# A change to a kernel

A Trainium2 kernel in raw Bass. Each change is traced through the code before it is run; then its result is given, and at the end why.

## The inputs

From the reference program:

~~~python
D_MODEL = 1024
BATCH = 1
SEQ = 256
DEPTH = 2
MEM_LEN = 256
MIX_WIDTH = D_MODEL
HG_WIDTH = MIX_WIDTH // 2
HG_HEADS = 4
HG_DK = HG_WIDTH // HG_HEADS
HG_DV = HG_WIDTH // HG_HEADS
HG_CHUNK = 64
ATT_WIDTH = MIX_WIDTH - HG_WIDTH
ATT_HEADS = 8
ATT_DH = ATT_WIDTH // ATT_HEADS
DILATED_PATTERNS = ((128, 1), (512, 4), (2048, 16))
ROPE_THETA = 10000.0
X_HEADS = 4
X_DH = D_MODEL // X_HEADS
N_GROUPS = 4
EXPERTS_PER_GROUP = 4
N_EXPERTS = N_GROUPS * EXPERTS_PER_GROUP
TOP_K_IN_GROUP = 2
EXPERT_FF = 512
NORM_EPS = 1e-6
IN_PROJ_WIDTH = 4 * HG_WIDTH + 3 * ATT_WIDTH
IN_SPLITS = (HG_WIDTH, 2 * HG_WIDTH, 3 * HG_WIDTH, 4 * HG_WIDTH,
             4 * HG_WIDTH + ATT_WIDTH, 4 * HG_WIDTH + 2 * ATT_WIDTH)
kernel_name = 'hybrid_hgrn2_dilated_attn_hmoe'
F32 = jnp.float32
_drawn_inputs = setup_inputs
def setup_inputs(seed: int = 0) -> dict:
    key = jax.random.key(seed)
    ks = jax.random.split(key, 24)
    def w(k, shape, fan_in):
        return jax.random.normal(k, shape, F32) * (fan_in ** -0.5)
    def gain(k, shape):
        return 1.0 + 0.02 * jax.random.normal(k, shape, F32)
    return {
        'x': jax.random.normal(ks[0], (BATCH, SEQ, D_MODEL), F32),
        'mem': jax.random.normal(ks[1], (BATCH, MEM_LEN, D_MODEL), F32),
        'positions': (jnp.arange(SEQ, dtype=jnp.int32)[None, :]
                      + jax.random.randint(ks[2], (BATCH, 1), 0, 4096, dtype=jnp.int32)),
        'norm_mix': gain(ks[3], (DEPTH, D_MODEL)),
        'w_in': w(ks[4], (DEPTH, D_MODEL, IN_PROJ_WIDTH), D_MODEL),
        'hg_lower_bounds': 1.0 + 0.1 * jax.random.normal(ks[5], (DEPTH, HG_WIDTH), F32),
        'hg_out_norm': gain(ks[6], (DEPTH, HG_WIDTH)),
        'w_out': w(ks[7], (DEPTH, MIX_WIDTH, D_MODEL), MIX_WIDTH),
        'norm_cross': gain(ks[8], (DEPTH, D_MODEL)),
        'norm_mem': gain(ks[9], (DEPTH, D_MODEL)),
        'wq_x': w(ks[10], (DEPTH, D_MODEL, D_MODEL), D_MODEL),
        'wkv_x': w(ks[11], (DEPTH, D_MODEL, 2 * D_MODEL), D_MODEL),
        'wo_x': w(ks[12], (DEPTH, D_MODEL, D_MODEL), D_MODEL),
        'norm_ffn': gain(ks[13], (DEPTH, D_MODEL)),
        'w_router_group': w(ks[14], (DEPTH, D_MODEL, N_GROUPS), D_MODEL),
        'w_router_expert': w(ks[15], (DEPTH, D_MODEL, N_EXPERTS), D_MODEL),
        'w_gate': w(ks[16], (DEPTH, N_EXPERTS, D_MODEL, EXPERT_FF), D_MODEL),
        'w_up': w(ks[17], (DEPTH, N_EXPERTS, D_MODEL, EXPERT_FF), D_MODEL),
        'w_down': w(ks[18], (DEPTH, N_EXPERTS, EXPERT_FF, D_MODEL), EXPERT_FF),
        'norm_final': gain(ks[19], (D_MODEL,)),
    }
def setup_inputs(seed=0):
    import zlib
    import numpy as np
    out = dict(_drawn_inputs(seed))
    spreads = {}
    factors = {'norm_cross': 4.041, 'norm_mem': 3.051, 'norm_final': 2.844}
    for name, (base, spread) in spreads.items():
        noise = np.random.default_rng([zlib.crc32(name.encode()), seed]).standard_normal(out[name].shape)
        drawn = base * np.exp(spread * noise) if base else spread * noise
        out[name] = __import__('jax').numpy.asarray(drawn.astype(out[name].dtype))
    for name, factor in factors.items():
        out[name] = (out[name] * factor).astype(out[name].dtype)
    return out
~~~

## The kernel

This version passes the check below. Parts that the changes do not touch are left out, as marked.

~~~python
from contextlib import ExitStack
import numpy as np
import concourse.bass as bass
from concourse import mybir
P = 128
ALU = mybir.AluOpType
ACT = mybir.ActivationFunctionType
F32 = mybir.dt.float32
I32 = mybir.dt.int32
BF16 = mybir.dt.bfloat16
AX = mybir.AxisListType.X
D = 1024
C = D // P
T = 256
M = T // P
DEPTH = 2
HG_HEADS = 4
ATT_HEADS = 8
# ... lines 19 to 25 left out
NEG = -1.0e30
# ... lines 27 to 34 left out
def job_list():
    quarters = [(m, c) for m in range(M) for c in range(2)]
    jobs = [(f"kv{j}", "A") for j in range(8)]
    jobs += [(f"t1_{m}{c}", "D") for m, c in quarters]
    jobs += [(f"{name}{k}", "A") for name in ("hf", "hq") for k in range(2)]
    jobs += [("hi0", "A")]
    for j, (name, who) in enumerate(BETWEEN):
        jobs += [(name, who)] + [(f"lev{j}_{m}", "D") for m in range(M)]
    jobs += [("hg1", "D")] + [(f"{name}{m}", "A") for name in ("qT", "kT") for m in range(M)]
    jobs += [("cross", "D")]
    jobs += [(f"s{k}", "D") for k in range(6)]
    jobs += [(f"hp{m}", "D") for m in range(M)]
# ... lines 47 to 60 stand in the diff
NAMES = [n for n, _ in JOBS]
NJ = len(JOBS)
# ... lines 63 to 65 left out
LAST_USE = {"hf": "hf1", "hq": "hq1", "hi": "hi1", "aq": "aq1", "ak": "ak1", "av": "av1", "hg": "hg1",
            "k0": "kv1", "k1": "kv3", "v0": "kv5", "v1": "kv7", "o0": "wo01", "o1": "wo11",
            "q0": "qx1", "q1": "qx3", "p0": "ox01", "p1": "ox11", "router": "rt"}
# ... lines 69 to 71 left out
CAP = 64
ROUTED_JOBS = 12
DENSE_JOBS = 20
DENSE_LINKS = 12
ROUTED_LINKS = 5
class Chain:
    def __init__(self, eng, sem, base=0):
        self.eng, self.sem, self.base, self.n = eng, sem, base, 0
    def link(self, ins):
# ... lines 81 to 87 stand in the diff
        def sb(name, shape, dt=F32):
            return ctx.enter_context(nc.sbuf_tensor(name, shape, dt))
        def sem(name):
            return ctx.enter_context(nc.semaphore(name))
        ring = sb("ring", [P, SLOTS, 4096])
        x = sb("x", [P, M, D])
        xs = sb("xs", [P, M, D])
        hT = sb("hT", [P, C, T])
        memT = sb("memT", [P, C, T])
# ... lines 97 to 101 left out
        S = sb("S", [P, M, HG_HEADS, P])
        PT = sb("PT", [P, 3, ATT_HEADS, P])
# ... lines 104 to 106 left out
        lev = sb("lev", [P, 8, P])
        bias0 = sb("bias0", [P, P])
        bias10 = sb("bias10", [P, P])
        cnt = sb("cnt", [P, 2, P])
        ident = sb("ident", [P, P])
        columns = sb("columns", [P, P], BF16)
        gains = sb("gains", [P, DEPTH, 40])
# ... lines 114 to 116 left out
        sm = sb("sm", [P, 112])
        wsm = sb("wsm", [P, 242])
        early = PT[:, 2, 6:8, :].rearrange("p a t -> p (a t)")
        gates = sb("gates", [P, M, N_EXPERTS])
        before = sb("before", [P, P], BF16)
        ones = sb("ones", [P, P], BF16)
# ... lines 123 to 127 left out
        E = work[:, :, :].rearrange("p a b -> p (a b)")
# ... lines 129 to 132 left out
        ss = sm[:, 0:2]
        rstd = sm[:, 2:4]
# ... lines 135 to 137 left out
        rden = sm[:, 36:52].rearrange("p (m h) -> p m h", m=M)
        xmx = sm[:, 52:60].rearrange("p (m h) -> p m h", m=M)
        xden = sm[:, 60:68].rearrange("p (m h) -> p m h", m=M)
        xrd = sm[:, 68:76].rearrange("p (m h) -> p m h", m=M)
        expo = sm[:, 76:84]
        mss = sm[:, 84:86]
        mrs = sm[:, 86:88]
        msq = sm[:, 88:96]
        posf = sm[:, 96:98]
# ... lines 147 to 153 stand in the diff
        ident_done = sem("ident_done")
        mem_sq, mem_rstd, mem_scaled, mem_tr, mem_kept = (sem(n) for n in ("mem_sq", "mem_rstd", "mem_scaled", "mem_tr", "mem_kept"))
# ... lines 156 to 160 left out
        empt = {"A": sem("emptied_by_scalar"), "D": sem("emptied_by_vector")}
        sq_done = sem("sq_done")
        rstd_done = sem("rstd_done")
        normed = sem("normed")
# ... lines 165 to 170 left out
        memg_done = sem("memg_done")
# ... lines 172 to 184 left out
        def per_layer(name):
            return [sem(f"{name}{l}") for l in range(DEPTH)]
# ... lines 187 to 206 left out
        def wait_emptied(eng, L, name):
            who = EMPTIER[name]
            eng.wait_ge(empt[who], L * EMPTIED[who] + NTH[name])
# ... lines 210 to 242 left out
        io16 = wsm[:, 160:176]
        slotf = wsm[:, 216:220].rearrange("p (m k) -> p m k", m=M)
        base16 = wsm[:, 224:240]
# ... lines 246 to 261 left out
        def either_way(eng, L, routed, dense, routed_first=None, routed_last=None, dense_first=None, dense_last=None):
# ... lines 263 to 276 left out
                if dense_last:
                    dense_last()
# ... lines 279 to 289 stand in the diff
                        if L:
                            sp.wait_ge(slots_read, 3 * PAIRS * L + s // 2 + 1)
                    else:
                        wait_job(sp, L, LAST_USE[UNITS[u - SLOTS]])
                    src, n = unit_source(L, u)
                    sp.dma_start(unit(name, n), src).then_inc(loaded[s], 16)
                with sp.Fori(0, PAIRS) as p:
                    for s in range(SLOTS):
                        e = sp.snap(2 * p + N_EXPERTS * L + s % 2)
                        wait_job(sp, L, LAST_USE[UNITS[(MIX_ROUNDS - 1) * SLOTS + s]])
                        sp.wait_ge(slots_read, 3 * PAIRS * L + s // 2 + 1 + 3 * p)
# ... lines 301 to 304 left out
        def _(pe):
            def wait_unit(L, name):
                u = UNITS.index(name)
                pe.wait_ge(loaded[u % SLOTS], 16 * ROUNDS * L + 16 * (u // SLOTS + 1))
# ... lines 309 to 323 left out
            def project(L, name, lhs, m, w):
                b = open_bank(L, name)
                for c in range(C):
                    last = nc.tensor.matmul(b[:, :], lhs[:, c, m * P:(m + 1) * P], w[:, c, :], start=(c == 0), stop=(c == C - 1))
                close(last)
            def project_T(L, name, rhs, w, n2):
                b = open_bank(L, name)
                for k in range(2):
                    for c in range(C):
                        last = nc.tensor.matmul(b[:, k * T:(k + 1) * T], w[:, c, (n2 + k) * P:(n2 + k + 1) * P],
# ... lines 334 to 355 stand in the diff
                    pe.wait_ge(normed, 6 * L + m + 1)
                    for c2 in range(2):
                        transposes(L, f"t1_{m}{c2}", by_columns(xs, m, c2))
                wait_emptied(pe, L, "t1_11")
                for name in ("hf", "hq"):
                    wait_unit(L, name)
                    for k in range(2):
                        project_T(L, f"{name}{k}", hT, unit(name), 2 * k)
# ... lines 364 to 425 left out
                for m in range(M):
                    for g in range(2):
                        wait_emptied(pe, L, f"et{g}" if m == 0 else f"et{4 + g}")
                        b = open_bank(L, f"ap{m}{g}")
                        for i in range(4):
                            h = 4 * g + i
                            o = b[:, i * P:i * P + DH + 1]
                            last = nc.tensor.matmul(o, PT[:, 2 * m, h, :], vaug[:, m, h, :], start=True, stop=(m == 0))
                            if m:
                                last = nc.tensor.matmul(o, PT[:, 1, h, :], vaug[:, 0, h, :], start=False, stop=True)
                        close(last)
                for m in range(M):
# ... lines 438 to 447 stand in the diff
                    for c2 in range(2):
                        transposes(L, f"t3_{m}{c2}", by_columns(xs, m, c2))
                wait_emptied(pe, L, "t3_11")
                for k in range(4):
                    wait_unit(L, f"q{k // 2}")
                    project_T(L, f"qx{k}", hT, unit(f"q{k // 2}"), 2 * (k % 2))
# ... lines 454 to 476 left out
                        close(last)
                for m in range(M):
# ... lines 479 to 488 stand in the diff
                    for c2 in range(2):
                        transposes(L, f"t5_{m}{c2}", by_columns(xs, m, c2))
# ... lines 491 to 494 left out
                for c in range(C):
                    last = nc.tensor.matmul(b[0:NR, 0:T], unit("router", NR)[:, c, :], hT[:, c, :], start=(c == 0), stop=(c == C - 1))
# ... lines 497 to 595 left out
                either_way(pe, L, routed, dense, first_rows, routed_banks, None, dense_banks)
        @block.scalar
# ... lines 598 to 622 stand in the diff
                act.wait_ge(y_done, 4 * L)
                with nc.allow_non_contiguous_dma(reason="one row to all partitions"):
                    act.dma_start(og[:, :], og_in[L:L + 1, :].rearrange("l n -> (l n)").partition_broadcast(P)).then_inc(og_loaded, 16)
                def empty(name, dst, func=ACT.Copy, scale=1.0, view=None):
# ... lines 627 to 636 left out
                if L == 0:
                    act.wait_ge(x_loaded, 16)
# ... lines 639 to 670 left out
                for m in range(M):
                    wait_job(act, L, f"hp{m}")
                    nc.scalar.activation(rot[:, m * W:(m + 1) * W], bank(f"hp{m}")[:, :], ACT.Square).then_inc(hsq_done, 1)
                def rows_T(t):
                    for m in range(M):
                        for c2 in range(2):
                            empty(f"{t}_{m}{c2}", hT[:, 4 * c2:4 * c2 + 4, m * P:(m + 1) * P],
# ... lines 678 to 685 stand in the diff
                for m in range(M):
                    for g in range(2):
                        act.wait_ge(xmax_done, 4 * L + 2 * m + g + 1)
                        for i in range(2):
                            h = 2 * g + i
                            last = nc.scalar.activation(Px[:, m, h, :], bank(f"sx{m}{g}")[:, i * T:(i + 1) * T], ACT.Exp,
# ... lines 692 to 699 stand in the diff
                    last = nc.scalar.activation(lexp[:, m, :], logits[:, m, 0:N_GROUPS], ACT.Exp, bias=ngmx[:, m:m + 1],
                                                accum_out=gsum[:, m:m + 1])
# ... lines 702 to 704 left out
                def routed(p):
                    jobs = 2 + ROUTED_JOBS * p
                    act.wait_ge(r_jobs[L], jobs + 1)
                    nc.scalar.activation(rexp, banks[2][:, :], ACT.Exp, scale=-1.0).then_inc(r_gexp[L], 1)
                    act.wait_ge(r_jobs[L], jobs + 3)
                    nc.scalar.activation(gatedT, banks[7][:, 0:M * P].rearrange("p (m t) -> p m t", m=M), ACT.Copy).then_inc(r_evac[L], 1)
                    act.wait_ge(r_jobs[L], jobs + 4)
                    nc.scalar.activation(ractT, banks[4][:, :].rearrange("p (c t) -> p c t", c=4), ACT.Copy).then_inc(r_evac[L], 1)
                    for n in range(2):
                        act.wait_ge(r_jobs[L], jobs + 5 + n)
                        nc.scalar.activation(yrows[:, n * W:(n + 1) * W], banks[5 + n][:, :], ACT.Copy).then_inc(r_evac[L], 1)
                def dense(p):
                    n4 = 4 * p + 4
                    for b2 in range(2):
                        for m in range(M):
                            act.wait_ge(d_jobs[L], DENSE_JOBS * p + 10 * b2 + m + 1)
                            act.wait_ge(d_act[L], n4 + 2 * b2)
                            nc.scalar.activation(gexp[:, m, :], banks[m][:, :], ACT.Exp, scale=-1.0).then_inc(d_gexp[L], 1)
# ... lines 723 to 727 left out
            act.wait_ge(x_done, DEPTH)
            act.wait_ge(y_done, 4 * DEPTH)
            with nc.allow_non_contiguous_dma(reason="one row to all partitions"):
                act.dma_start(Vx[:, 0, :], nf_in.partition_broadcast(P)).then_inc(nf_loaded, 16)
            squares(6 * DEPTH)
            for m in range(M):
                act.wait_ge(fin_done, m + 1)
                act.dma_start(out[m * P:(m + 1) * P, :], xs[:, m, :]).then_inc(out_done, 16)
            act.wait_ge(out_done, 16 * M)
        @block.gpsimd
        def _(pool):
            chain = Chain(pool, pool_chain)
            link = chain.link
            nc.gpsimd.memset(sm[:, :], 0.0).then_inc(zeroed, 1)
            pool.wait_ge(zeroed, 1)
            nc.gpsimd.iota(PT[:, 0, 0, :].bitcast(I32), pattern=[[1, P]], base=P, channel_multiplier=-1)
            nc.gpsimd.iota(PT[:, 1, 0, :].bitcast(I32), pattern=[[1, P]], base=0, channel_multiplier=0)
            nc.gpsimd.iota(PT[:, 1, 1, :].bitcast(I32), pattern=[[0, P]], base=0, channel_multiplier=1).then_inc(iota_done, 1)
            nc.gpsimd.iota(io16, pattern=[[1, N_EXPERTS]], base=0, channel_multiplier=0, allow_small_or_imprecise_dtypes=True)\
              .then_inc(iota_done, 1)
# ... lines 748 to 754 left out
            nc.gpsimd.memset(pad8[:, :, :], NEG)
            nc.gpsimd.memset(vaug[:, :, :, :], 1.0).then_inc(zeroed, 1)
# ... lines 757 to 774 stand in the diff
                for prev, cu in zip([F] + tots, tots):
                    pv = prev.rearrange("p a (b u) -> p a b u", u=2)
# ... lines 777 to 779 left out
                for j in range(7):
                    h = 1 << j
                    tj = [F] + tots
                    for m in range(M):
                        kv = K[:, :, m * P:(m + 1) * P].rearrange("p a (b u i) -> p a b u i", u=2, i=h)[:, :, :, 0, :]
                        tv = tj[j][:, :, m * (P // h):(m + 1) * (P // h)].rearrange("p a (b u) -> p a b u", u=2)[:, :, :, 1]
                        wait_job(pool, L, f"lev{j + 1}_{m}")
# ... lines 787 to 789 left out
                for m in range(M):
                    pool.wait_ge(hms_done, 2 * L + m + 1)
                    root(hrs[:, m, :], hss[:, m, :], P, HG_HEADS).then_inc(hrs_done, 1)
# ... lines 793 to 796 left out
                with pool.If(fullest <= CAP):
                    pool.wait_ge(r_rowsT[L], 2 * PAIRS + 2)
                    if L + 1 < DEPTH:
                        memory(L + 1)
                with pool.Else():
# ... lines 802 to 809 stand in the diff
            link = chain.link
            V = nc.vector
            for l in range(DEPTH):
                dve.sem_inc(d_act[l], 4)
# ... lines 814 to 856 stand in the diff
            link(V.tensor_tensor(mx, lb[0], lb[1], ALU.max))
            V.tensor_tensor(ex[0], lb[0], mx, ALU.subtract)
            V.tensor_tensor(ex[1], lb[1], mx, ALU.subtract).then_inc(lb_max, 1)
            link(V.tensor_copy(posf, early[:, 0:M].bitcast(I32)))
            for m in range(M):
                last = V.tensor_scalar(sinT[:, m, :], early[:, 64:96], posf[:, m:m + 1], None, ALU.mult)
# ... lines 863 to 869 left out
            c2 = float(np.float32(np.round((two_pi - c1) * 2.0 ** 20) / 2.0 ** 20))
            c3 = float(two_pi - c1 - c2)
            for table, shift in ((red, 0.25), (ang, 0.0)):
                link(V.tensor_scalar(turns, ang, 1.0 / two_pi, shift, ALU.mult, ALU.add))
                link(V.tensor_scalar(turns, turns, MAGIC, None, ALU.add))
                link(V.tensor_scalar(turns, turns, MAGIC, None, ALU.subtract))
                link(V.scalar_tensor_tensor(table, turns, -c1, ang, ALU.mult, ALU.add))
                link(V.scalar_tensor_tensor(table, turns, -c2, table, ALU.mult, ALU.add))
                link(V.scalar_tensor_tensor(table, turns, -c3, table, ALU.mult, ALU.add))
                if shift:
# ... lines 880 to 885 stand in the diff
            V.tensor_tensor(ex[0], ex[0], tot, ALU.mult)
            link(V.tensor_tensor(ex[1], ex[1], tot, ALU.mult))
            link(V.tensor_tensor(lb[1], ex[0], ex[1], ALU.add))
            V.tensor_tensor(lb[0], ex[0], ex[0], ALU.subtract)
            link(V.tensor_tensor(lb[1], lb[1], ex[0], ALU.subtract))
            for l in range(DEPTH):
                last = V.tensor_scalar(ex[l], lb[l], -1.0, 1.0, ALU.mult, ALU.add)
# ... lines 893 to 902 stand in the diff
                def rows_T(t, g0):
                    for m in range(M):
                        for c2 in range(2):
                            wait_job(dve, L, f"{t}_{m}{c2}")
# ... lines 907 to 913 stand in the diff
                link(V.tensor_scalar(Fall, Fall, 1.0, None, ALU.add))
                link(V.reciprocal(Fall, Fall))
                for a in range(HG_HEADS):
                    last = V.tensor_scalar(F[:, a, :], F[:, a, :], gains[:, L, 36 + a:37 + a], gains[:, L, 32 + a:33 + a], ALU.mult, ALU.add)
                last.then_inc(f_done, 1)
                dve.wait_ge(f_done, 2 * L + 1)
                V.tensor_scalar(K[:, :, :].rearrange("p a t -> p (a t)"), Fall, -1.0, 1.0, ALU.mult, ALU.add).then_inc(f_done, 1)
                dve.wait_ge(og_loaded, 16 * L + 16)
                def rotate(w, m):
# ... lines 923 to 933 left out
                    V.tensor_tensor(r[:, :, 1, :], r[:, :, 1, :], b[:, :, 0, :], ALU.add).then_inc(rot_done, 1)
# ... lines 935 to 943 left out
                for j, (name, _) in enumerate(BETWEEN):
# ... lines 945 to 948 left out
                    for m in range(M):
                        wait_job(dve, L, f"lev{j}_{m}")
# ... lines 951 to 980 left out
                for m in range(M):
                    dve.wait_ge(hsq_done, 2 * L + m + 1)
                    V.tensor_reduce(hss[:, m, :], rot[:, m * W:(m + 1) * W].rearrange("p (h v) -> p h v", v=P), AX, ALU.add).then_inc(hms_done, 1)
                wait_job(dve, L, "s5")
                for m in range(M):
# ... lines 986 to 990 left out
                    V.tensor_tensor(yh, yh, hrs[:, m, :].unsqueeze(2).to_broadcast([P, HG_HEADS, P]), ALU.mult).then_inc(y_done, 1)
                for k in range(6):
# ... lines 993 to 995 left out
                    emptied(V.tensor_tensor(PT[:, blk, 4 * (k % 2):4 * (k % 2) + 4, :], bank(f"et{k}")[:, :].rearrange("p (h t) -> p h t", t=P),
                                            c.unsqueeze(1).to_broadcast([P, 4, P]), ALU.mult))
                for m in range(M):
                    for g in range(2):
# ... lines 1000 to 1002 left out
                        link(V.reciprocal(rd.unsqueeze(2), o[:, :, DH:DH + 1]))
                        y = xs[:, m, W + g * 256:W + (g + 1) * 256].rearrange("p (h d) -> p h d", d=DH)
# ... lines 1005 to 1019 stand in the diff
                        wait_job(dve, L, f"sx{m}{g}")
                        mv = xmx[:, m, 2 * g:2 * g + 2]
# ... lines 1022 to 1029 left out
                for m in range(M):
                    for g in range(2):
                        wait_job(dve, L, f"px{m}{g}")
# ... lines 1033 to 1040 stand in the diff
                wait_emptied(dve, L, "rl")
                link(V.tensor_copy(pad8[:, :, 0:N_GROUPS], logits[:, :, 0:N_GROUPS]))
# ... lines 1043 to 1045 left out
                V.tensor_scalar(ngmx.unsqueeze(2), top8[:, :, 0:1], -1.0, None, ALU.mult).then_inc(lmax_done, 1)
# ... lines 1047 to 1063 left out
                V.tensor_tensor(e2.unsqueeze(2), top8[:, :, 1:2], top8[:, :, 0:1], ALU.subtract).then_inc(lmax_done, 1)
# ... lines 1065 to 1077 left out
                V.tensor_tensor(chosen[:, :, :], one2[:, :, 0, :], one2[:, :, 1, :], ALU.add).then_inc(chosen_done, 1)
# ... lines 1079 to 1094 left out
                def rows_transposed(jobs):
                    for c2 in range(2):
                        dve.wait_ge(r_jobs[L], jobs + c2 + 1)
                        V.tensor_tensor(rowsT[:, 4 * c2:4 * c2 + 4, :], banks[c2][:, :].rearrange("p (c t) -> p c t", c=4),
                                        gains[:, L, 24 + 4 * c2:28 + 4 * c2].unsqueeze(2).to_broadcast([P, 4, P]), ALU.mult).then_inc(r_rowsT[L], 1)
# ... lines 1100 to 1109 left out
                def routed(p):
                    inner = Chain(dve, r_chain[L], ROUTED_LINKS * p + 1)
                    jobs = 2 + ROUTED_JOBS * p
# ... lines 1113 to 1117 left out
                    V.tensor_tensor(gated[:, :, :], gated[:, :, :], hot1[:, :, :], ALU.add).then_inc(r_hot[L], 1)
# ... lines 1119 to 1126 left out
                    V.tensor_tensor(ract, banks[3][:, :], rexp, ALU.mult).then_inc(r_act[L], 1)
                    taken(r_jobs[L], jobs + 6)
                    rows_transposed(jobs + 6)
                    for n in range(2):
                        for m in range(M):
                            dve.wait_ge(r_jobs[L], jobs + 9 + 2 * n + m)
# ... lines 1133 to 1145 left out
                def dense(p):
                    inner = Chain(dve, d_chain[L], DENSE_LINKS * p + 2)
                    jobs = DENSE_JOBS * p
                    for b2 in range(2):
                        for m in range(M):
# ... lines 1151 to 1155 left out
                            dve.wait_ge(d_jobs[L], jobs + 10 * b2 + 2 + m + 1)
                            V.tensor_tensor(actb[:, m, :], banks[2 + m][:, :], g, ALU.mult).then_inc(d_act[L], 1)
                        for m in range(M):
                            for n in range(2):
                                dve.wait_ge(d_jobs[L], jobs + 10 * b2 + 4 + 3 * m + 1 + n + 1)
                                xv = x[:, m, n * W:(n + 1) * W]
                                gate = gates[:, m, bass.ds(2 * p + b2, 1)]
                                V.scalar_tensor_tensor(xv, banks[5 + n][:, :], gate, xv, ALU.mult, ALU.add).then_inc(d_added[L], 1)
                    for done in (12, 14, 20):
                        taken(d_jobs[L], jobs + done)
                    assert inner.n == DENSE_LINKS
                def all_added():
                    dve.wait_ge(d_added[L], 8 * PAIRS + 8)
# ... lines 1169 to 1179 stand in the diff
    import concourse.bacc as _bacc
    from concourse import mybir as _mybir
    from concourse.bass_utils import run_bass_kernel_spmd as _run
# ... lines 1183 to 1189 stand in the diff
    nc = _bacc.Bacc("TRN2", target_bir_lowering=False, num_devices=1)
    arrays = {f"in_{n}": a[n] for n in _INS}
    args = [nc.dram_tensor(f"in_{n}", a[n].shape, _mybir.dt.from_np(a[n].dtype), kind="ExternalInput").ap() for n in _INS]
    out = nc.dram_tensor("out", (T, D), F32, kind="ExternalOutput").ap()
    trunk(nc, *args, out)
    r = _run(nc, [arrays], core_ids=[0])
    return r.results[0]["out"].reshape(1, T, D)
~~~

## The check

Each version is built for the chip and then run in the instruction-level simulator with its race detector on. The run must end, and the outputs must be finite and agree with the reference within bounds. A version can fail by a data race, a semaphore race, a deadlock, NaN or inf, wrong values, a read of memory that it has not written, or a refusal by the build. The simulator fills memory that was never written with NaN and refuses most reads of bytes that still belong to an earlier tile.

## Change 1, to the kernel above

~~~diff
--- before.py
+++ after.py
@@ -47,14 +47,14 @@
     jobs += [(f"et{k}", "D") for k in range(6)]
     jobs += [(f"ap{m}{g}", "D") for m, g in quarters]
     jobs += [(f"t2_{m}{c}", "A") for m, c in quarters]
-    jobs += [(f"wo{n}{m}", "D") for n in range(2) for m in range(M)]
+    jobs += [(f"wo{n}{m}", "D") for m in range(M) for n in range(2)]
     jobs += [(f"t3_{m}{c}", "D") for m, c in quarters]
     jobs += [(f"qx{k}", "A") for k in range(4)]
     jobs += [(f"sx{m}{g}", "A") for m, g in quarters]
     jobs += [(f"pt{m}{c}", "D") for m, c in quarters]
     jobs += [(f"px{m}{g}", "D") for m, g in quarters]
     jobs += [(f"t4_{m}{c}", "A") for m, c in quarters]
-    jobs += [(f"ox{n}{m}", "D") for n in range(2) for m in range(M)]
+    jobs += [(f"ox{n}{m}", "D") for m in range(M) for n in range(2)]
     jobs += [(f"t5_{m}{c}", "D") for m, c in quarters]
     return jobs + [("rt", "A"), ("rl", "D"), ("rank", "D")]
 JOBS = job_list()
@@ -81,7 +81,7 @@
         self.n += 1
         ins.then_inc(self.sem, 1)
         self.eng.wait_ge(self.sem, self.base + self.n)
-def trunk(nc, x_in, mem_in, pos_in, inv_in, gains_in, lb_in, og_in, w_in, w_out, wq, wkv, wo, w_router,
+def trunk(nc, x_in, mem_in, pos_in, inv_in, gains_in, og_in, w_in, w_out, wq, wkv, wo, w_router,
           w_gate, w_up, w_down, nf_in, out):
     ctx = ExitStack()
     with ctx:
@@ -147,7 +147,9 @@
         sq = rot[:, 0:D]
         banks = [ctx.enter_context(nc.psum_tensor(f"bank{i}", [P, W], F32)) for i in range(8)]
         loaded = [sem(f"loaded{s}") for s in range(SLOTS)]
-        x_loaded, mem_loaded, small_loaded = sem("x_loaded"), sem("mem_loaded"), sem("small_loaded")
+        x_loaded, small_loaded = sem("x_loaded"), sem("small_loaded")
+        mem_loaded = [sem(f"mem_loaded{m}") for m in range(M)]
+        mem_gained = sem("mem_gained")
         og_loaded, nf_loaded = sem("og_loaded"), sem("nf_loaded")
         iota_done, masks_done, tables_done = sem("iota_done"), sem("masks_done"), sem("tables_done")
         zeroed = sem("zeroed")
@@ -279,11 +281,15 @@
         block = ctx.enter_context(nc.Block())
         @block.sync
         def _(sp):
-            sp.dma_start(E[:, 0:M * D].rearrange("p (m d) -> p m d", m=M), mem_in.rearrange("(m p) d -> p m d", p=P))\
-              .then_inc(mem_loaded, 16)
+            for m in range(M):
+                sp.dma_start(E[:, m * D:(m + 1) * D], mem_in[m * P:(m + 1) * P, :]).then_inc(mem_loaded[m], 16)
+            sp.dma_start(gains[:, :, 0:36], gains_in).then_inc(small_loaded, 16)
             for L in range(DEPTH):
                 for u, name in enumerate(UNITS):
                     if L == 0 and u == 1:
+                        with nc.allow_non_contiguous_dma(reason="small vectors, once"):
+                            sp.dma_start(early[:, 0:M].bitcast(I32), pos_in.rearrange("(m p) -> p m", p=P)).then_inc(small_loaded, 16)
+                            sp.dma_start(early[:, 64:96], inv_in.partition_broadcast(P)).then_inc(small_loaded, 16)
                         sp.dma_start(x[:, :, :], x_in.rearrange("(m p) d -> p m d", p=P)).then_inc(x_loaded, 16)
                     s = u % SLOTS
                     if u < SLOTS:
@@ -334,22 +340,25 @@
                                                 rhs[:, c, :], start=(c == 0), stop=(c == C - 1))
                 close(last)
             pe.wait_ge(ident_done, 2)
-            pe.wait_ge(mem_scaled, 2)
             memrow = E[:, 0:M * D].rearrange("p (m d) -> p m d", m=M)
             for m in range(M):
+                pe.wait_ge(mem_scaled, m + 1)
                 for c2 in range(2):
                     b = banks[4 + 2 * m + c2]
                     for k, s in enumerate(by_columns(memrow, m, c2)):
                         last = nc.tensor.transpose(b[:, k * P:(k + 1) * P], s, ident[:, :])
                     last.then_inc(mem_tr, 1)
-            pe.wait_ge(mem_kept, 4)
+            pe.wait_ge(mem_gained, 4)
             for L in range(DEPTH):
-                pe.wait_ge(memg_done, L + 1)
+                if L:
+                    pe.wait_ge(memg_done, L)
                 for j in range(8):
                     if j < 4:
                         wait_unit(L, f"k{j // 2}")
                         project_T(L, f"kv{j}", hT, unit(f"k{j // 2}"), 2 * (j % 2))
                     else:
+                        if j == 4 and L == 0:
+                            pe.wait_ge(mem_kept, 4)
                         wait_unit(L, f"v{(j - 4) // 2}")
                         project(L, f"kv{j}", hT, j % 2, unit(f"v{(j - 4) // 2}"))
                 for m in range(M):
@@ -438,10 +447,10 @@
                     pe.wait_ge(y_done, 4 * L + 2 + m + 1)
                     for c2 in range(2):
                         transposes(L, f"t2_{m}{c2}", by_columns(xs, m, c2))
-                wait_emptied(pe, L, "t2_11")
-                for n in range(2):
-                    wait_unit(L, f"o{n}")
-                    for m in range(M):
+                for m in range(M):
+                    wait_emptied(pe, L, f"t2_{m}1")
+                    for n in range(2):
+                        wait_unit(L, f"o{n}")
                         project(L, f"wo{n}{m}", hT, m, unit(f"o{n}"))
                 for m in range(M):
                     pe.wait_ge(normed, 6 * L + 2 + m + 1)
@@ -479,10 +488,10 @@
                     wait_emptied(pe, L, f"px{m}1")
                     for c2 in range(2):
                         transposes(L, f"t4_{m}{c2}", by_columns(xs, m, c2))
-                wait_emptied(pe, L, "t4_11")
-                for n in range(2):
-                    wait_unit(L, f"p{n}")
-                    for m in range(M):
+                for m in range(M):
+                    wait_emptied(pe, L, f"t4_{m}1")
+                    for n in range(2):
+                        wait_unit(L, f"p{n}")
                         project(L, f"ox{n}{m}", hT, m, unit(f"p{n}"))
                 for m in range(M):
                     pe.wait_ge(normed, 6 * L + 4 + m + 1)
@@ -598,25 +607,26 @@
         def _(act):
             for l in range(DEPTH):
                 act.sem_inc(d_actT[l], 4)
-            with nc.allow_non_contiguous_dma(reason="small vectors, once"):
-                for l in range(DEPTH):
-                    act.dma_start(gains[:, l, 0:32].rearrange("p (g c) -> p g c", g=4),
-                                  gains_in[:, l, :].rearrange("g (p c) -> p g c", c=C)).then_inc(small_loaded, 16)
-                    act.dma_start(gains[:, l, 32:36], lb_in[l, :].rearrange("(h p) -> p h", p=P)).then_inc(small_loaded, 16)
-                act.dma_start(early[:, 0:M].bitcast(I32), pos_in.rearrange("(m p) -> p m", p=P)).then_inc(small_loaded, 16)
-                act.dma_start(early[:, 64:96], inv_in.partition_broadcast(P)).then_inc(small_loaded, 16)
-            act.wait_ge(mem_loaded, 16)
             act.wait_ge(zeroed, 1)
+            nc.scalar.activation(sm[:, 108:109], sm[:, 109:110], ACT.Square)
             for m in range(M):
+                act.wait_ge(mem_loaded[m], 16)
                 nc.scalar.activation(sq, E[:, m * D:(m + 1) * D], ACT.Square, accum_out=mss[:, m:m + 1]).then_inc(mem_sq, 1)
                 act.wait_ge(mem_sq, m + 1)
+            for m in range(M):
+                for c2 in range(2):
+                    act.wait_ge(mem_gained, 2 * m + c2 + 1)
+                    nc.scalar.activation(memT[:, 4 * c2:4 * c2 + 4, m * P:(m + 1) * P],
+                                         banks[4 + 2 * m + c2][:, :].rearrange("p (c t) -> p c t", c=4), ACT.Copy).then_inc(mem_kept, 1)
             act.wait_ge(lb_max, 1)
             nc.scalar.activation(gains[:, :, 36:40], gains[:, :, 36:40], ACT.Exp).then_inc(lb_exp, 1)
             act.wait_ge(trig_arg, 1)
             nc.scalar.activation(cosT[:, :, :], cosT[:, :, :], ACT.Sin)
             nc.scalar.activation(sinT[:, :, :], sinT[:, :, :], ACT.Sin).then_inc(tables_done, 1)
-            def squares(count):
-                for m in range(M):
+            def squares(count, ready=None):
+                for m in range(M):
+                    if ready:
+                        wait_emptied(act, L, f"{ready}{m}")
                     nc.scalar.activation(sq, x[:, m, :], ACT.Square, accum_out=ss[:, m:m + 1]).then_inc(sq_done, 1)
                     act.wait_ge(sq_done, count + m + 1)
             for L in range(DEPTH):
@@ -678,8 +688,7 @@
                                   view=bank(f"{t}_{m}{c2}")[:, :].rearrange("p (c t) -> p c t", c=4))
                 wait_job(act, L, "kv7")
                 rows_T("t2")
-                wait_emptied(act, L, "wo11")
-                squares(6 * L + 2)
+                squares(6 * L + 2, "wo1")
                 act.wait_ge(hms_done, 2 * L + 2)
                 for k in range(4):
                     empty(f"qx{k}", QxT[:, 2 * k:2 * k + 2, :], view=halves(f"qx{k}"))
@@ -692,8 +701,7 @@
                                                         bias=xmx[:, m, h:h + 1], scale=X_DH ** -0.5, accum_out=xden[:, m, h:h + 1])
                         last.then_inc(empt["A"], 1)
                 rows_T("t4")
-                wait_emptied(act, L, "ox11")
-                squares(6 * L + 4)
+                squares(6 * L + 4, "ox1")
                 empty("rt", early[0:20, 0:T], view=bank("rt")[0:20, 0:T])
                 act.wait_ge(lmax_done, 2 * L + 1)
                 for m in range(M):
@@ -757,18 +765,19 @@
             def root(dst, src, n, width):
                 link(nc.gpsimd.tensor_scalar(dst, src, 1.0 / n, EPS, ALU.mult, ALU.add))
                 return nc.gpsimd.tensor_tensor(dst, dst, expo[:, 0:width], ALU.pow)
-            pool.wait_ge(mem_sq, 2)
-            root(mrs, mss, D, 2).then_inc(mem_rstd, 1)
+            for m in range(M):
+                pool.wait_ge(mem_sq, m + 1)
+                root(mrs[:, m:m + 1], mss[:, m:m + 1], D, 1).then_inc(mem_rstd, 1)
             def memory(L):
-                pool.wait_ge(small_loaded, 96)
+                pool.wait_ge(small_loaded, 48)
                 pool.wait_ge(mem_kept, 4)
                 nc.gpsimd.tensor_tensor(hT[:, :, :], memT[:, :, :], gains[:, L, 16:24].unsqueeze(2).to_broadcast([P, C, T]), ALU.mult)\
                   .then_inc(memg_done, 1)
-            memory(0)
             for L in range(DEPTH):
                 def norm(k):
-                    pool.wait_ge(sq_done, 6 * L + 2 * k + 2)
-                    root(rstd, ss, D, 2).then_inc(rstd_done, 1)
+                    for m in range(M):
+                        pool.wait_ge(sq_done, 6 * L + 2 * k + m + 1)
+                        root(rstd[:, m:m + 1], ss[:, m:m + 1], D, 1).then_inc(rstd_done, 1)
                 norm(0)
                 tot_n = 0
                 pool.wait_ge(f_done, 2 * L + 2)
@@ -802,8 +811,9 @@
                     pool.wait_ge(d_jobs[L], DENSE_JOBS * PAIRS)
                     if L + 1 < DEPTH:
                         memory(L + 1)
-            pool.wait_ge(sq_done, 6 * DEPTH + 2)
-            root(rstd, ss, D, 2).then_inc(rstd_done, 1)
+            for m in range(M):
+                pool.wait_ge(sq_done, 6 * DEPTH + m + 1)
+                root(rstd[:, m:m + 1], ss[:, m:m + 1], D, 1).then_inc(rstd_done, 1)
         @block.vector
         def _(dve):
             chain = Chain(dve, dve_chain)
@@ -814,43 +824,18 @@
                 dve.sem_inc(d_added[l], 8)
                 dve.sem_inc(r_added[l], 4)
             dve.sem_inc(slots_read, 3)
-            dve.wait_ge(mem_rstd, 1)
-            dve.wait_ge(mem_loaded, 16)
             for m in range(M):
+                dve.wait_ge(mem_loaded[m], 16)
+                dve.wait_ge(mem_rstd, m + 1)
                 V.tensor_scalar(E[:, m * D:(m + 1) * D], E[:, m * D:(m + 1) * D], mrs[:, m:m + 1], None, ALU.mult).then_inc(mem_scaled, 1)
+            dve.wait_ge(small_loaded, 48)
             for m in range(M):
                 for c2 in range(2):
                     dve.wait_ge(mem_tr, 2 * m + c2 + 1)
-                    V.tensor_copy(memT[:, 4 * c2:4 * c2 + 4, m * P:(m + 1) * P],
-                                  banks[4 + 2 * m + c2][:, :].rearrange("p (c t) -> p c t", c=4)).then_inc(mem_kept, 1)
-            dve.wait_ge(iota_done, 2)
-            dve.wait_ge(zeroed, 2)
-            dif, fi, pi = (PT[:, 0, 0, :].bitcast(I32), PT[:, 1, 0, :].bitcast(I32), PT[:, 1, 1, :].bitcast(I32))
-            tmp = PT[:, 2, 0, :].bitcast(I32)
-            ge, le, m4, m16 = (PT[:, 2, k, :] for k in range(1, 5))
-            V.tensor_scalar(ge, dif, float(P), None, ALU.is_ge)
-            V.tensor_scalar(le, dif, float(P), None, ALU.is_le)
-            link(V.tensor_scalar(tmp, dif, 3, None, ALU.bitwise_and))
-            link(V.tensor_scalar(m4, tmp, 0.0, None, ALU.is_equal))
-            link(V.tensor_scalar(tmp, dif, 15, None, ALU.bitwise_and))
-            link(V.tensor_scalar(m16, tmp, 0.0, None, ALU.is_equal))
-            V.tensor_scalar(before[:, :], dif, float(P), None, ALU.is_gt)
-            V.memset(ones[:, :], 1.0)
-            V.tensor_scalar(base16, io16, float(CAP), None, ALU.mult)
-            V.tensor_scalar(bias0[:, :], le, 1.0, -NEG, ALU.subtract, ALU.mult)
-            link(V.tensor_tensor(bias10[:, :], ge, m4, ALU.max))
-            link(V.tensor_scalar(bias10[:, :], bias10[:, :], 1.0, -NEG, ALU.subtract, ALU.mult))
-            link(V.tensor_tensor(m4, m4, m16, ALU.add))
-            link(V.tensor_tensor(cnt[:, 1, :], le, m4, ALU.add))
-            link(V.tensor_scalar(m4, m4, 1.0, None, ALU.add))
-            link(V.tensor_tensor(cnt[:, 0, :], ge, m4, ALU.mult))
-            link(V.tensor_tensor(fi, fi, pi, ALU.bitwise_xor))
-            V.tensor_scalar(lev[:, 0, :], dif, float(P), None, ALU.is_equal)
-            for j in range(7):
-                link(V.tensor_scalar(tmp, fi, j, None, ALU.logical_shift_right))
-                link(V.tensor_scalar(lev[:, j + 1, :], tmp, 1.0, None, ALU.is_equal))
-                link(V.tensor_tensor(lev[:, j + 1, :], lev[:, j + 1, :], ge, ALU.mult))
-            dve.wait_ge(small_loaded, 96)
+                    V.tensor_tensor(hT[:, 4 * c2:4 * c2 + 4, m * P:(m + 1) * P],
+                                    banks[4 + 2 * m + c2][:, :].rearrange("p (c t) -> p c t", c=4),
+                                    gains[:, 0, 16 + 4 * c2:20 + 4 * c2].unsqueeze(2).to_broadcast([P, 4, P]), ALU.mult)\
+                     .then_inc(mem_gained, 1)
             lb = [gains[:, l, 32:36] for l in range(DEPTH)]
             ex = [gains[:, l, 36:40] for l in range(DEPTH)]
             mx, tot = early[:, 100:104], early[:, 104:108]
@@ -880,6 +865,33 @@
                     link(V.tensor_scalar(table, table, HALF_PI, None, ALU.add))
                 link(V.tensor_scalar(table, table, 3.1415925, -3.1415925, ALU.min, ALU.max))
             V.tensor_copy(sm[:, 106:107], sm[:, 107:108]).then_inc(trig_arg, 1)
+            dve.wait_ge(iota_done, 2)
+            dve.wait_ge(zeroed, 2)
+            dif, fi, pi = (PT[:, 0, 0, :].bitcast(I32), PT[:, 1, 0, :].bitcast(I32), PT[:, 1, 1, :].bitcast(I32))
+            tmp = PT[:, 2, 0, :].bitcast(I32)
+            ge, le, m4, m16 = (PT[:, 2, k, :] for k in range(1, 5))
+            V.tensor_scalar(ge, dif, float(P), None, ALU.is_ge)
+            V.tensor_scalar(le, dif, float(P), None, ALU.is_le)
+            link(V.tensor_scalar(tmp, dif, 3, None, ALU.bitwise_and))
+            link(V.tensor_scalar(m4, tmp, 0.0, None, ALU.is_equal))
+            link(V.tensor_scalar(tmp, dif, 15, None, ALU.bitwise_and))
+            link(V.tensor_scalar(m16, tmp, 0.0, None, ALU.is_equal))
+            V.tensor_scalar(before[:, :], dif, float(P), None, ALU.is_gt)
+            V.memset(ones[:, :], 1.0)
+            V.tensor_scalar(base16, io16, float(CAP), None, ALU.mult)
+            V.tensor_scalar(bias0[:, :], le, 1.0, -NEG, ALU.subtract, ALU.mult)
+            link(V.tensor_tensor(bias10[:, :], ge, m4, ALU.max))
+            link(V.tensor_scalar(bias10[:, :], bias10[:, :], 1.0, -NEG, ALU.subtract, ALU.mult))
+            link(V.tensor_tensor(m4, m4, m16, ALU.add))
+            link(V.tensor_tensor(cnt[:, 1, :], le, m4, ALU.add))
+            link(V.tensor_scalar(m4, m4, 1.0, None, ALU.add))
+            link(V.tensor_tensor(cnt[:, 0, :], ge, m4, ALU.mult))
+            link(V.tensor_tensor(fi, fi, pi, ALU.bitwise_xor))
+            V.tensor_scalar(lev[:, 0, :], dif, float(P), None, ALU.is_equal)
+            for j in range(7):
+                link(V.tensor_scalar(tmp, fi, j, None, ALU.logical_shift_right))
+                link(V.tensor_scalar(lev[:, j + 1, :], tmp, 1.0, None, ALU.is_equal))
+                link(V.tensor_tensor(lev[:, j + 1, :], lev[:, j + 1, :], ge, ALU.mult))
             dve.wait_ge(lb_exp, 1)
             link(V.tensor_tensor(tot, ex[0], ex[1], ALU.add))
             link(V.reciprocal(tot, tot))
@@ -893,10 +905,9 @@
             last.then_inc(gains_done, 1)
             dve.wait_ge(tables_done, 1)
             dve.wait_ge(gains_done, 1)
-            def scale_rows(L, k):
-                dve.wait_ge(rstd_done, 3 * L + k + 1)
-                for m in range(M):
-                    V.tensor_scalar(xs[:, m, :], x[:, m, :], rstd[:, m:m + 1], None, ALU.mult).then_inc(normed, 1)
+            def scale_tile(L, k, m):
+                dve.wait_ge(rstd_done, 6 * L + 2 * k + m + 1)
+                V.tensor_scalar(xs[:, m, :], x[:, m, :], rstd[:, m:m + 1], None, ALU.mult).then_inc(normed, 1)
             for L in range(DEPTH):
                 def emptied(ins):
                     ins.then_inc(empt["D"], 1)
@@ -907,7 +918,8 @@
                             emptied(V.tensor_tensor(hT[:, 4 * c2:4 * c2 + 4, m * P:(m + 1) * P],
                                                     bank(f"{t}_{m}{c2}")[:, :].rearrange("p (c t) -> p c t", c=4),
                                                     gains[:, L, g0 + 4 * c2:g0 + 4 * c2 + 4].unsqueeze(2).to_broadcast([P, 4, P]), ALU.mult))
-                scale_rows(L, 0)
+                for m in range(M):
+                    scale_tile(L, 0, m)
                 rows_T("t1", 0)
                 Fall = F[:, :, :].rearrange("p a t -> p (a t)")
                 wait_emptied(dve, L, "hf1")
@@ -1005,15 +1017,15 @@
                         emptied(V.tensor_tensor(y, o[:, :, 0:DH], rd.unsqueeze(2).to_broadcast([P, 4, DH]), ALU.mult))
                     wait_emptied(dve, L, f"ap{m}1")
                     V.tensor_copy(sm[:, 104:105], sm[:, 105:106]).then_inc(y_done, 1)
-                def add_rows(t):
-                    for n in range(2):
-                        for m in range(M):
+                def add_rows(t, k):
+                    for m in range(M):
+                        for n in range(2):
                             wait_job(dve, L, f"{t}{n}{m}")
                             xv = x[:, m, n * W:(n + 1) * W]
                             emptied(V.tensor_tensor(xv, bank(f"{t}{n}{m}")[:, :], xv, ALU.add))
-                    wait_emptied(dve, L, f"{t}11")
-                add_rows("wo")
-                scale_rows(L, 1)
+                        wait_emptied(dve, L, f"{t}1{m}")
+                        scale_tile(L, k, m)
+                add_rows("wo", 1)
                 rows_T("t3", 8)
                 for m in range(M):
                     for g in range(2):
@@ -1033,8 +1045,7 @@
                         y = xs[:, m, g * W:(g + 1) * W].rearrange("p (h d) -> p h d", d=T)
                         emptied(V.tensor_tensor(y, bank(f"px{m}{g}")[:, :].rearrange("p (h d) -> p h d", d=T),
                                                 xrd[:, m, 2 * g:2 * g + 2].unsqueeze(2).to_broadcast([P, 2, T]), ALU.mult))
-                add_rows("ox")
-                scale_rows(L, 2)
+                add_rows("ox", 2)
                 rows_T("t5", 24)
                 wait_job(dve, L, "rl")
                 emptied(V.tensor_copy(logits[:, :, :], bank("rl")[:, 0:40].rearrange("p (m n) -> p m n", m=M)))
@@ -1169,11 +1180,11 @@
                 dve.wait_ge(flag_done, L + 1)
                 either_way(dve, L, routed, dense, first_pair, routed_added, gates_of_all, all_added)
                 dve.sem_inc(x_done, 1)
-            dve.wait_ge(rstd_done, 3 * DEPTH + 1)
             dve.wait_ge(nf_loaded, 16)
             for m in range(M):
+                dve.wait_ge(rstd_done, 6 * DEPTH + m + 1)
                 V.scalar_tensor_tensor(xs[:, m, :], x[:, m, :], rstd[:, m:m + 1], Vx[:, 0, :], ALU.mult, ALU.mult).then_inc(fin_done, 1)
-_INS = ["x", "mem", "positions", "inv", "gains", "hg_lower_bounds", "hg_out_norm", "w_in", "w_out", "wq_x", "wkv_x", "wo_x",
+_INS = ["x", "mem", "positions", "inv", "gains", "hg_out_norm", "w_in", "w_out", "wq_x", "wkv_x", "wo_x",
         "w_router", "w_gate", "w_up", "w_down", "norm_final"]
 def kernel(**inputs):
     import numpy as _np
@@ -1183,7 +1194,10 @@
     a = {k: _np.ascontiguousarray(v) for k, v in inputs.items()}
     a["x"], a["mem"], a["positions"] = a["x"].reshape(T, D), a["mem"].reshape(T, D), a["positions"].reshape(T)
     a["inv"] = _np.power(_np.float32(ROPE_THETA), -_np.arange(0, DH, 2, dtype=_np.float32) / _np.float32(DH)).astype(_np.float32)
-    a["gains"] = _np.stack([a.pop("norm_mix"), a.pop("norm_cross"), a.pop("norm_mem"), a.pop("norm_ffn")])
+    norms = _np.stack([a.pop("norm_mix"), a.pop("norm_cross"), a.pop("norm_mem"), a.pop("norm_ffn")])
+    norms = norms.reshape(4, DEPTH, P, C).transpose(2, 1, 0, 3).reshape(P, DEPTH, 4 * C)
+    bounds = a.pop("hg_lower_bounds").reshape(DEPTH, HG_HEADS, P).transpose(2, 0, 1)
+    a["gains"] = _np.ascontiguousarray(_np.concatenate([norms, bounds], axis=2))
     a["w_router"] = _np.concatenate([a.pop("w_router_group"), a.pop("w_router_expert")], axis=2)
     for name in ("w_gate", "w_up", "w_down"):
         a[name] = a[name].reshape(DEPTH * N_EXPERTS, P, D * FF // P)
~~~

### Trace

1. Hunks in order.
- Job list: `wo` and `ox` become m-outer.
- `trunk` loses `lb_in`.
- `mem_loaded` becomes two semaphores and `mem_gained` is new.
- SP: two `mem` DMAs into `E`, one `gains` DMA, and the pos/inv DMAs into `early`.
- PE: per-m `mem_scaled`, `mem_gained`, `mem_kept` before `kv4`, `memg_done` only for L=1, and m-outer `wo`/`ox`.
- Scalar: small DMAs gone, a dummy Square on `sm[:, 108:110]`, the `memT` copies, and `squares` with `ready`.
- Pool: per-column roots, `memory(0)` gone.
- Vector: writes `hT` from banks 4..7, mask block moved after trig, `scale_tile`, new `add_rows`, final norm waits.
- Host: packing of `gains`, `_INS`.

2. Host layout. The norms stack is (4, 2, 1024), reshaped to (4, 2, 128, 8), so d = 8p + c, the old `"g (p c) -> p g c"`. `transpose(2, 1, 0, 3)` gives (p, l, g, c), flattened to 32 columns with norm_mem at 16:24. Bounds are (2, 4, 128) transposed to (p, l, h), the old `"(h p) -> p h"`, landing at 32:36. The concatenation is [128, 2, 36], equal to `gains[:, :, 0:36]`. `_INS` has gains then hg_out_norm, matching `gains_in, og_in`. Columns 36:40 are untouched by the DMA and first written by Vector through `ex`. Layout closes.

3. `small_loaded`. Three DMAs of 16 make 48, and every wait asks for the full 48, so no partial count is used. The latter two sit after unit 0's load on SP, which waits for nothing at L=0 (`if L:`). The Trainium skill warns about two in-flight DMAs on one semaphore with intermediate waits; there are none. The two `mem` DMAs have a semaphore each.

4. Start-up cycle? Scalar squares m=0 after `mem_loaded[0]`, `mem_sq`=1; Pool roots column 0, `mem_rstd`=1; Vector scales, `mem_scaled`=1; PE transposes into banks 4 and 5, `mem_tr` 1, 2. Scalar meanwhile squares m=1 without waiting for Vector. Vector then scales m=1, waits for 48, and writes `hT` with `mem_gained` 1..4. Scalar follows with `mem_kept` 1..4. Nothing upstream waits on a later item. `ident_done` preceded the mask block in the old Vector order too, since the old `mem_tr` waits came before it, so it cannot depend on the masks.

5. Banks 4..7: can two engines meet? Vector reads bank 4+i after `mem_tr` i+1; Scalar reads it only after `mem_gained` i+1. PE goes on to `kv0` after `mem_gained` 4, while Scalar may still read banks 4..7. Which banks do kv0..kv3 take? The bank mapping is in left-out lines; if jobs take banks by index modulo 8, they are 0..3, and `if j == 4 and L == 0: pe.wait_ge(mem_kept, 4)` guards 4..7. The printed lines are consistent with that, and show nothing against it.

6. `hT` and `memT`. PE reads `hT` after `mem_gained` 4. Vector next writes `hT` in `rows_T("t1")`, after job t1_00, which PE issues after kv7; matmuls complete in order per the Trainium skill's TensorE page. At L=1, `pe.wait_ge(memg_done, L)` asks for 1, and `memory(1)` is now the first increment. It reads `memT` behind `mem_kept` 4. Counts agree.

7. Initial zeroing of `sm`. Vector's wait `zeroed` 2 now comes after it writes `posf` and reads `sm[:, 107:108]`. Could it precede Pool's memset? Vector has passed `mem_rstd`, which Pool raises after `pool.wait_ge(zeroed, 1)`. Scalar's dummy Square sits behind `act.wait_ge(zeroed, 1)`, and column 109 is zero by then. Column 108 has no other printed user. Ordered.

8. Mask block moved past trig. It reads the iotas in `PT[:, 0, 0]`, `PT[:, 1, 0:2]` and writes `PT[:, 2, 0:5]` and, in place, `PT[:, 1, 0]`. `early` is `PT[:, 2, 6:8]`, so pos, inv, `mx` and `tot` are disjoint. `turns` and `red` are bound in left-out lines; if `turns` lay over an iota tile the masks would be wrong, but this cannot be decided from the printed lines. Scalar's Sin runs beside the masks on `cosT`/`sinT` only. `bias0`, `cnt`, `lev` and `base16` are read later in Vector's order, and PE reads `before` after Vector's later `chosen_done`. The chain total is the same; only the order differs. The `iota_done` and `zeroed` waits moved with the block.

9. `wo` order. Jobs: wo00, wo10, wo01, wo11. PE: m=0 with n=0,1, then m=1: same. `add_rows`: same. `wait_emptied(pe, L, "t2_01")` covers `hT[:, :, 0:128]` for m=0; Scalar still writes columns 128:256, disjoint. `LAST_USE` o0 = wo01 and o1 = wo11 remain the last readers. PE needs o1 before wo01; o1 sits in another slot than o0, and its load waits for the unit SLOTS earlier, never for o0. The `ox` set is identical with p0/p1 and t4.

10. Interleave of `add_rows` with the norm, L=0, k=1. Vector adds wo00 and wo10, and waits for its own completion. Scalar passes `wait_emptied(act, 0, "wo10")`, squares `x[:, 0]`, `sq_done`=3. Pool waits 6*0+2+0+1=3, `rstd_done`=3. `scale_tile(0, 1, 0)` waits 3. Then wo01/wo11, 4 and 4. PE fills the banks for wo01 and wo11 without needing the scaling, so no cycle. Last in the loop, L=1, k=2, m=1: 6+4+1+1=12 on both. Final: 13 and 14, against `6 * DEPTH + m + 1`.

11. Does the early write of `xs[:, 0]` hit a reader? PE issued all t2 transposes before wo00, so job wo10 done means they finished; the same for t4 before ox. PE's next read waits `normed` 6L+2+m+1, order unchanged. Is `ss` or `rstd` overwritten early? `ss[:, 0]` is rewritten after wo10's add, which follows Vector's previous scale of both rows, itself after Pool's roots. Column 1 is separate bytes. In `squares`, `sq` is rewritten for m=1 only after Scalar waits on its own `sq_done`. Closed.

12. Legality. Vector's new `tensor_tensor` has one PSUM input, fp32 SBUF output and the operand shape of `rows_T`. Scalar's PSUM copy is legal, and Pool's width-1 ops touch only SBUF. `squares` uses `L` only when `ready` is given, inside the loop. The pos/inv DMAs keep the non-contiguous permission, and the gains DMA has contiguous 36-element runs.

13. Weighing. No printed line yields a fault. The riskiest new access is Scalar's late read of banks 4..7 beside PE's kv projections, closed by `pe.wait_ge(mem_kept, 4)` at j == 4 if the unseen mapping is by index. The unseen binding of `turns` is the other residue. The forecast is a pass.

Verdict before the run: it passes the check (chance of passing: 87 in 100).

### Result

The version passed the check.

## Why change 1 passed

A near version failed with a data race:

~~~text
PsumBankConflict: PSUM bank conflict (core 0): DVE READ(bank4) and the earlier Activation READ(bank4) both use PSUM bank 4, partitions 0-31, and nothing orders them: the earlier instruction is Activation instruction #4 and engine DVE is only synchronized with Activation instructions through #3.
Prior Instruction I-2633 : ACT Activation wait:S[mem_tr]>=1 out=[dt.float32@memT_set:[[2048, 128], [256, 4], [1, 128]]] in=[dt.float32@bank4_set:[[512, 128], [1, 512]], 0, 1, 0] func=ActivationFunctionType.Copy  update:S[mem_kept]++1
[cut]
~~~

From that version to this one:

~~~diff
--- before.py
+++ after.py
@@ -349,5 +349,4 @@
                         last = nc.tensor.transpose(b[:, k * P:(k + 1) * P], s, ident[:, :])
                     last.then_inc(mem_tr, 1)
-            pe.wait_ge(mem_kept, 4)
             pe.wait_ge(mem_gained, 4)
             for L in range(DEPTH):
@@ -359,4 +358,6 @@
                         project_T(L, f"kv{j}", hT, unit(f"k{j // 2}"), 2 * (j % 2))
                     else:
+                        if j == 4 and L == 0:
+                            pe.wait_ge(mem_kept, 4)
                         wait_unit(L, f"v{(j - 4) // 2}")
                         project(L, f"kv{j}", hT, j % 2, unit(f"v{(j - 4) // 2}"))
@@ -615,5 +616,5 @@
             for m in range(M):
                 for c2 in range(2):
-                    act.wait_ge(mem_tr, 2 * m + c2 + 1)
+                    act.wait_ge(mem_gained, 2 * m + c2 + 1)
                     nc.scalar.activation(memT[:, 4 * c2:4 * c2 + 4, m * P:(m + 1) * P],
                                          banks[4 + 2 * m + c2][:, :].rearrange("p (c t) -> p c t", c=4), ACT.Copy).then_inc(mem_kept, 1)
~~~

The fragile place is banks 4 to 7 at start-up. After PE's transposes each bank has two readers: Vector, which multiplies it by the gains into `hT`, and Scalar, which copies it into `memT`. The message states the rule: two engines reading one bank on the same partitions need an order. The Trainium skill's PSUM page agrees, reads against reads included.

In the near version Scalar waited on `mem_tr`, the semaphore Vector also waits on, so both could read bank 4 together. The message names that pair: DVE READ(bank4) and Activation READ(bank4), the latter with `wait:S[mem_tr]>=1`.

Here Scalar waits with `act.wait_ge(mem_gained, 2 * m + c2 + 1)`. Vector raises `mem_gained` on the instruction that reads the same bank, so bank 4+i is copied only after Vector's read of it completes. The waits go one way, Vector then Scalar, so there is no cycle.

The copies now end later. PE starts on `mem_gained` 4 and waits for `mem_kept` 4 before `kv4`. That this guards banks 4 to 7 rests on the left-out bank mapping; the clean run agrees with it. In the kernel before the change Vector alone read these banks, `mem_kept` came from that read, and PE waited for all four.

On a chip. No chip run of this version is shown, and a pass in the simulator leaves that open.

The trace in hindsight. The forecast was right. Step 5 decided it: Vector reads after `mem_tr` i+1 and Scalar only after `mem_gained` i+1, so each bank's two reads are ordered. Step 13 ranked Scalar's late read of banks 4..7 beside PE's kv projections as the riskiest access; the near version failed on the reader pair that step 5 had already closed. Steps 5 and 8 rested on left-out lines, the bank mapping and the binding of `turns`; the clean run settles both doubts for the simulator. The recounts hold: 48 for `small_loaded`, 12 on both sides at L=1, k=2, m=1, then 13 and 14.

To carry over. When a change gives a PSUM bank a second reading engine on the same partitions, check that one reader waits for the other's read to complete, not only for the producer, and that the next writer of the bank waits for the last reader.
